# A change to a kernel

A Trainium2 kernel in raw Bass for eight cores. Each change is traced through the code before it is run; then its result is given, and at the end why.

## The inputs

From the reference program:

~~~python
D_MODEL = 1024
BATCH = 1
SEQ = 2048
DEPTH = 1
HEAD_DIM = 64
N_HEADS_A = 8
N_KV_HEADS_A = 2
GROUP_A = N_HEADS_A // N_KV_HEADS_A
N_HEADS_B = 8
WINDOW_A = 128
DILATED_PATTERNS = ((128, 1), (512, 4), (2048, 16))
ROPE_THETA = 500000.0
ROPE_DIM = HEAD_DIM // 4
D_FF = 4 * D_MODEL
BLOCK = 128
EPS = 1e-6
WIDTH_QA = N_HEADS_A * HEAD_DIM
WIDTH_KA = N_KV_HEADS_A * HEAD_DIM
WIDTH_B = N_HEADS_B * HEAD_DIM
MIX_WIDTH = WIDTH_QA + WIDTH_B
PROJ_WIDTH = WIDTH_QA + 2 * WIDTH_KA + 3 * WIDTH_B
SPLITS = (WIDTH_QA,
          WIDTH_QA + WIDTH_KA,
          WIDTH_QA + 2 * WIDTH_KA,
          WIDTH_QA + 2 * WIDTH_KA + WIDTH_B,
          WIDTH_QA + 2 * WIDTH_KA + 2 * WIDTH_B)
kernel_name = "hymba_swa_sink_dilated_hybrid"
_drawn_inputs = setup_inputs
def setup_inputs(seed: int = 0) -> dict:
    key = jax.random.key(seed)
    ks = jax.random.split(key, 14)
    f32 = jnp.float32
    x = jax.random.normal(ks[0], (BATCH, SEQ, D_MODEL), f32)
    offsets = jax.random.randint(ks[1], (BATCH, 1), 0, 4096, dtype=jnp.int32)
    positions = offsets + jnp.arange(SEQ, dtype=jnp.int32)[None, :]
    gain = lambda k, n: 1.0 + 0.1 * jax.random.normal(k, (DEPTH, n), f32)
    return {
        "x": x,
        "positions": positions,
        "attn_norm_gain": gain(ks[2], D_MODEL),
        "w_in": jax.random.normal(ks[3], (DEPTH, D_MODEL, PROJ_WIDTH), f32) * D_MODEL ** -0.5,
        "q_norm_a": gain(ks[4], HEAD_DIM),
        "k_norm_a": gain(ks[5], HEAD_DIM),
        "sinks_a": 0.5 * jax.random.normal(ks[6], (DEPTH, N_HEADS_A), f32),
        "q_norm_b": gain(ks[7], HEAD_DIM),
        "k_norm_b": gain(ks[8], HEAD_DIM),
        "w_out": jax.random.normal(ks[9], (DEPTH, MIX_WIDTH, D_MODEL), f32) * MIX_WIDTH ** -0.5,
        "mlp_norm_gain": gain(ks[10], D_MODEL),
        "w_up": jax.random.normal(ks[11], (DEPTH, D_MODEL, D_FF), f32) * D_MODEL ** -0.5,
        "w_down": jax.random.normal(ks[12], (DEPTH, D_FF, D_MODEL), f32) * D_FF ** -0.5,
    }
def setup_inputs(seed=0):
    import zlib
    import numpy as np
    out = dict(_drawn_inputs(seed))
    spreads = {}
    factors = {'q_norm_a': 5.175, 'k_norm_a': 4.576, 'sinks_a': 64.0, 'q_norm_b': 6.0, 'k_norm_b': 6.687}
    for name, (base, spread) in spreads.items():
        noise = np.random.default_rng([zlib.crc32(name.encode()), seed]).standard_normal(out[name].shape)
        drawn = base * np.exp(spread * noise) if base else spread * noise
        out[name] = __import__('jax').numpy.asarray(drawn.astype(out[name].dtype))
    for name, factor in factors.items():
        out[name] = (out[name] * factor).astype(out[name].dtype)
    return out
~~~

## The kernel

This version passes the check below. Parts that the changes do not touch are left out, as marked.

~~~python
from contextlib import ExitStack
import concourse.bass as bass
from concourse import mybir
P = 128
F32 = mybir.dt.float32
F32R = mybir.dt.float32r
BF16 = mybir.dt.bfloat16
I32 = mybir.dt.int32
ALU = mybir.AluOpType
ACT = mybir.ActivationFunctionType
AX = mybir.AxisListType
HD = 64
# ... lines 13 to 15 left out
EPS = 1e-6
# ... lines 17 to 22 left out
CORES = 8
SPAN, QUERY_SPANS = 128, 4
# ... lines 25 to 31 stand in the diff
TOK = Q_TILES * P
FAR = (5, 6, 7, 8)
KEYS_B = tuple(FAR + (9, 10) + tuple(range(g + 1)) + (2 + g, 3 + g) for g in range(Q_TILES))
KEYS_A = tuple(tuple(range(g + 1)) + (2 + g, 3 + g) for g in range(Q_TILES))
# ... lines 36 to 38 left out
NORMS = 3
DENS = 4
SLOTS = 4
STAGES_1, STAGES_2 = 3, 4
BLOCKS = 4
IN_PIECES = 2 + 4 * UNITS
OUT_PIECES = (HEADS_A + HEADS_B) * HD // P
# ... lines 46 to 52 stand in the diff
OUT_ORDER = tuple(m for first, end in MIX_PARTS for m in range(first, end))
def wait(eng, sem, count):
    if count > 0:
        eng.wait_ge(sem, count)
# ... lines 57 to 65 left out
def keys_of(gi):
    _, group, _, g = item(gi)
    return (KEYS_B if group == "b" else KEYS_A)[g]
def score_pieces(gi):
    _, group, _, g = item(gi)
# ... lines 71 to 73 left out
CHUNKS_A = LOCAL_TILES
CHUNKS_U = Q_TILES + TILES
CHUNKS = CHUNKS_A + CHUNKS_U * UNITS
def chunk(c):
# ... lines 78 to 94 left out
    before = (w if w < IN_PIECES else w - OUT_PIECES) - SLOTS
# ... lines 96 to 99 left out
GROUPS = [("k_a", 0, 0, 3), ("k_a", 0, 3, 2)]
# ... lines 101 to 109 left out
    kind, u, t0, nt = GROUPS[n]
# ... lines 111 to 113 left out
def attention_beats(gis):
# ... lines 115 to 120 left out
    for n, (gi, k) in enumerate(blocks):
        at, last = gis.index(gi), k == len(in_blocks(keys_of(gi))) - 1
# ... lines 123 to 136 left out
    for n, beat in enumerate(beats[ahead:]):
        gaps[first + n * (last - first + 1) // (len(beats) - ahead)] += beat
# ... lines 139 to 173 stand in the diff
            g[15] += turn_group("k_a", 0, 3)
            g[17] += turn_group("q", 0, 0, 1)
# ... lines 176 to 187 left out
        for at, group in norms.items():
# ... lines 189 to 216 left out
    for k, beat in enumerate(beats):
# ... lines 218 to 226 left out
        elif k > scored and len(out[1]) > 1:
            tail.append(out[1].pop(0))
    tail += out[1][:-1] + [("turn_m", 1, 2), ("turn_h", 0, 0), ("turn_h", 0, 1)]
    tail += [out[1][-1], ("h", 1), ("up", 0), ("turn_h", 1, 0), ("turn_h", 1, 1), ("up", 1)]
# ... lines 231 to 237 stand in the diff
    ROW_B = [P * len(KEYS_B[g]) for g in range(Q_TILES)]
    FAR_W = P * len(FAR)
    FIRST, REST = slice(0, D // 2), slice(D // 2, D)
    NEAR_W = [r - FAR_W for r in ROW_B]
    steps = schedule()
    use = turn_uses(steps)
    mlp_pieces = mlp_order(w_up.shape[0])
    with ExitStack() as ctx:
        def sb(name, shape, dt=F32):
            return ctx.enter_context(nc.sbuf_tensor(name, shape, dt))
        def sem(name):
            return ctx.enter_context(nc.semaphore(name))
        def psum(name, shape):
            return ctx.enter_context(nc.psum_tensor(name, shape, F32))
        stage = sb("w_stage", [P, STAGES_1, D])
        mix = sb("mix", [P, Q_TILES, D])
        kT_b = sb("kT_b", [P, 2, TILES * P], F32R)
# ... lines 255 to 260 stand in the diff
        far = sb("far_mask_rows", [P, FAR_W], BF16)
        near = sb("near_mask_rows", [P, sum(NEAR_W)])
        a_rows = sb("a_mask_rows", [P, a_mask.shape[1]], BF16)
        probs = [sb(f"probs{k}", [P, max(ROW_B)]) for k in range(PROBS)]
        pT = sb("probsT", [P, 2, BLOCKS * P])
        raw = h[:].rearrange("p t (s d) -> p (t s) d", d=HD)
# ... lines 267 to 272 stand in the diff
        posf = sb("posf", [P, TILES])
        frq = sb("frq", [P, ROPE_HALF])
# ... lines 275 to 282 stand in the diff
        den = sb("den", [P, DENS])
# ... lines 284 to 294 stand in the diff
        w_landed = [sem(f"w_landed{b}") for b in range(STAGES_1)]
        w_hi_done, w_lo_done = sem("w_hi_done"), sem("w_lo_done")
        x_begun, w_begun = sem("x_begun"), [sem(f"w_begun{w}") for w in range(2)]
# ... lines 298 to 303 stand in the diff
        g_sq_done, g_var_done, g_ln_done, g_root_done = (sem(f"g_{k}_done") for k in ("sq", "var", "ln", "root"))
        g_link, pool_link, qk_ready = sem("g_link"), sem("pool_link"), sem("qk_ready")
        t_done, t_hi_done = sem("t_done"), sem("t_hi_done")
        t_free = [sem(f"t_free{b}") for b in range(2)]
        s_done, s_read = sem("s_done"), sem("s_read")
        sink_in, exp_done = sem("sink_in"), sem("exp_done")
        pv_done, den_done, o_read = sem("pv_done"), sem("den_done"), sem("o_read")
        out_done, own_landed, h_ready, hg_ready = sem("out_done"), sem("own_landed"), sem("h_ready"), sem("hg_ready")
# ... lines 312 to 319 left out
        hi_seq = {s: k for k, s in enumerate(s for s in use if s[0] != "turn_p")}
        p_turns = [s[1:] for s in use if s[0] == "turn_p"]
        p_slot = {s: k % 2 for k, s in enumerate(p_turns)}
        previous_p = {s: p_turns[k - 2] for k, s in enumerate(p_turns) if k >= 2}
# ... lines 324 to 331 stand in the diff
            tu = use[s]
            eng.wait_ge(t_free[tu % 2], tu // 2 + 1)
        def x_tile(j):
            return probs[j % X_RING][:, 0:D]
        def last_turn(gi):
            return use["turn_p", gi, len(in_blocks(keys_of(gi))) - 1]
        def x_batch(t):
            return next(b for b, (first, end) in enumerate(X_BATCHES) if first <= t < end)
# ... lines 340 to 343 left out
        def scaled(w, cols):
            blocks = stage[:, w % STAGES_1, cols].rearrange("p (k n) -> p k n", n=P)
            k0, k1 = cols.start // P, cols.stop // P
# ... lines 347 to 354 left out
        def pairs(n, b):
            kind, _, t0, nt = GROUPS[n]
            return [raw_slot(kind, t0 + t) + 2 * b for t in range(nt)]
        def qk_parts(n, b):
            kind, _, t0, nt = GROUPS[n]
            own = (slice(0, HD), slice(HD, P))
            out = []
            for e in range(2):
                if kind == "q":
                    hi, lo = (qT[:, 2 * b + e, part, :] for part in range(2))
                    out.append((own[e], [hi[own[e], :], hi[own[1 - e], :]], [lo[own[e], :], lo[own[1 - e], :]]))
                else:
                    keys = (kT_b if kind == "k_b" else kT_a)[:, e, t0 * P:(t0 + nt) * P]
                    out.append((own[e], [keys[own[e], :]], [keys[own[1 - e], :]]))
# ... lines 369 to 377 stand in the diff
            return room[:, MIX_TILES[s[1]], first:end, :]
        def split_blocks(s):
            blocks = BLOCKS
# ... lines 381 to 393 left out
        def neg_mask(gi, k):
            _, group, _, g = item(gi)
# ... lines 396 to 403 left out
        @block.sync
# ... lines 405 to 412 stand in the diff
                sp.dma_start(stage[:, w % STAGES_1, :], source(w)).then_inc(w_landed[w % STAGES_1], 16)
            sp.dma_start(pos[:], positions).then_inc(pos_landed, 16)
            sp.dma_start(attn_gains[:], attn_gain).then_inc(gain_landed, 16)
            for cols, x_sem, w_sems in ((FIRST, x_begun, w_begun), (REST, x_landed[0], w_landed)):
                for w in range(2):
                    sp.dma_start(stage[:, w, cols], w_in[w][:, cols]).then_inc(w_sems[w], 16)
                sp.dma_start(x_tile(0)[:, cols], x[0][:, cols]).then_inc(x_sem, 16)
            load_x(1)
# ... lines 421 to 446 stand in the diff
                load_w(w)
        @block.scalar
        def _(act):
            nc.scalar.preload_act_table_set("trig_and_small")
            def rope():
# ... lines 452 to 454 left out
            def tables():
                nc.scalar.preload_act_table_set("natural_log_exp_and_others")
            def begin_piece(w):
                act.wait_ge(begun_scaled, w + 1)
                nc.scalar.activation(place(w)[0][:, FIRST], stage[:, w, FIRST], ACT.Copy).then_inc(w_hi_begun, 1)
            def round_piece(w):
                cols = REST if w < 2 else slice(0, D)
# ... lines 462 to 464 left out
                    act.wait_ge(w_scaled, w + 1)
# ... lines 466 to 477 stand in the diff
                nc.scalar.activation(x_ln[:, cols], x_var[:, cols], ACT.Ln).then_inc(x_ln_done, 1)
                act.wait_ge(x_ln_done, b + 1)
                nc.scalar.activation(x_root[:, cols], x_ln[:, cols], ACT.Exp, scale=-0.5).then_inc(x_root_done, 1)
            def split(*s):
                act.wait_ge(t_done, use[s] + 1)
                nc.scalar.activation(split_target(s, xT_hi), split_blocks(s), ACT.Copy).then_inc(t_hi_done, 1)
            def read_chunk(c):
                kind, u, t = chunk(c)
                act.wait_ge(proj_done, c + 1)
                act.wait_ge(x_inv_done, x_batch(t) + 1)
                width = 4 if kind == "q" else 2
                if kind != "kv_a" and u:
                    n = next(n for n, g in enumerate(GROUPS) if g[0] == ("q" if kind == "q" else "k_b")
                             and g[1] == u - 1 and g[2] <= t < g[2] + g[3])
                    for b in range(2 if kind == "q" else 1):
                        act.wait_ge(t_done, use["turn_qk", n, b] + 1)
                elif kind == "kv_b" and raw_slot("k_b", t) >= RAW_KA:
                    act.wait_ge(t_done, use["turn_qk", GROUP_AT["k_a", 0, 3], 0] + 1)
                first = raw_slot({"q": "q", "kv_b": "k_b", "kv_a": "k_a"}[kind], t)
                nc.scalar.activation(raw[:, first:first + width, :],
                                     proj_ps[:, c % 2, 0:width * HD].rearrange("p (h d) -> p h d", d=HD), ACT.Copy,
                                     scale=x_inv[:, t:t + 1]).then_inc(raw_out, 1)
            def norm_root(n):
# ... lines 501 to 504 left out
                nc.scalar.activation(g_root[:, n % NORMS, 0:heads], g_ln[:, n % NORMS, 0:heads], ACT.Exp,
                                     scale=-0.5).then_inc(g_root_done, 1)
# ... lines 507 to 512 stand in the diff
                ins.then_inc(t_hi_done, 1)
            def exp(gi):
# ... lines 515 to 521 left out
                wait(act, o_read, gi - DENS + 1)
                nc.scalar.activation(row, row, ACT.Exp, scale=-1.0, bias=neg_max[:, gi % PROBS, last:last + 1],
                                     accum_out=den[:, gi % DENS:gi % DENS + 1]).then_inc(exp_done, 1)
            def turn_p(gi, k):
                tu = use["turn_p", gi, k]
                if tu % 2 == 0:
                    blocks = len(in_blocks(keys_of(gi))[k])
                    act.wait_ge(t_done, tu + 1)
# ... lines 530 to 536 stand in the diff
                    does[s[0]](*s[1:])
                elif s in hi_seq:
                    split(*s)
        @block.gpsimd
# ... lines 541 to 546 stand in the diff
                ins.then_inc(pool_link, 1)
                pool.wait_ge(pool_link, links[0])
            def scale_piece(w):
                if w >= IN_PIECES:
                    return
                pool.wait_ge(w_landed[w % STAGES_1], 16 * (w // STAGES_1 + 1))
# ... lines 553 to 558 stand in the diff
                heads = nt * per
                first = raw_slot(kind, t0)
# ... lines 561 to 564 left out
                wait(pool, qk_ready, n)
                var, root, inv, tmp = (t[:, n % NORMS, 0:heads] for t in (g_var, g_root, g_inv, g_tmp))
# ... lines 567 to 586 left out
                link(nc.gpsimd.tensor_tensor(x2s, x2, s_t, ALU.mult))
                nc.gpsimd.tensor_tensor(x1, x1, c_t, ALU.mult)
                link(nc.gpsimd.tensor_tensor(x2, x2, c_t, ALU.mult))
# ... lines 590 to 596 stand in the diff
        @block.vector
        def _(dve):
# ... lines 599 to 603 left out
            def angles(c):
# ... lines 605 to 612 left out
                if c in (2, 3):
                    magic = 1.5 * 2.0 ** 23
                    scale = {2: 4096.0, 3: 1.0}[c]
# ... lines 616 to 619 left out
                if c == 4:
                    rope_step(nc.vector.tensor_scalar(turns[:], ang[:], -1.0, None, ALU.mult))
                    rope_step(nc.vector.tensor_tensor(turns[:], turns[:], ang[:], ALU.max))
                    nc.vector.tensor_scalar(cos[:], turns[:], -1.0, TWO_PI / 4, ALU.mult, ALU.add).then_inc(rope_dve, 1)
# ... lines 624 to 628 left out
            def scale_begun(w):
# ... lines 630 to 632 left out
                nc.vector.tensor_tensor(blocks, blocks, by, ALU.mult).then_inc(begun_scaled, 1)
            def begin_piece(w):
                hi, lo = place(w)
# ... lines 636 to 638 left out
            def split_piece(w):
                hi, lo = place(w)
                cols = REST if w < 2 else slice(0, D)
# ... lines 642 to 652 stand in the diff
                nc.vector.scalar_tensor_tensor(x_inv[:, cols], x_tm2[:, cols], 1.5, root, ALU.add, ALU.mult) \
                    .then_inc(x_inv_done, 1)
            def split(*s):
                dve.wait_ge(t_hi_done, hi_seq[s] + 1)
                nc.vector.tensor_tensor(split_target(s, xT_lo), split_blocks(s), split_target(s, xT_hi).bitcast(F32),
                                        ALU.subtract).then_inc(t_free[use[s] % 2], 1)
            def read_chunk(c):
# ... lines 660 to 663 left out
                dve.wait_ge(x_inv_done, x_batch(t) + 1)
# ... lines 665 to 667 left out
            def constants():
# ... lines 669 to 673 left out
                nc.vector.tensor_scalar(neg_sink[:], neg_sink[:], -1.0, None, ALU.mult).then_inc(consts_ready, 1)
            def norm(n):
                heads = GROUPS[n][3] * (4 if GROUPS[n][0] == "q" else 2)
                ss, var = (t[:, n % NORMS, 0:heads] for t in (g_ss, g_var))
                kind, _, t0, _ = GROUPS[n]
# ... lines 679 to 681 left out
                wait(dve, g_link, n)
                wait(dve, qk_ready, n - NORMS + 1)
                if n == 0:
                    dve.wait_ge(rope_done, 1)
                nc.vector.tensor_tensor(sq[:, 0:heads, :], qk, qk, ALU.mult).then_inc(g_sq_done, 1)
                dve.wait_ge(g_sq_done, n + 1)
                nc.vector.tensor_reduce(ss, sq[:, 0:heads, :], AX.X, ALU.add).then_inc(g_link, 1)
                dve.wait_ge(g_link, n + 1)
                nc.vector.tensor_scalar(var, ss, 1.0 / HD, EPS, ALU.mult, ALU.add).then_inc(g_var_done, 1)
            def turn_qk(n, b):
# ... lines 692 to 696 left out
                ins.then_inc(t_free[use[s] % 2], 1)
            def least(gi, k):
                u, group, e, g = item(gi)
                head = 2 * u + e
                row, best = probs[gi % PROBS], neg_max[:, gi % PROBS, :]
# ... lines 702 to 709 stand in the diff
                    width = P * len(KEYS_A[g])
                    nc.vector.tensor_copy(row[:, width:width + 1], neg_sink[:, head:head + 1]).then_inc(sink_in, 1)
                widths = [w for _, w in pieces_by_run(gi)]
                col, width = sum(widths[:k]), widths[k]
                sp = scores_before[gi] + k
                dve.wait_ge(s_done, sp + 1)
                if k:
                    dve.wait_ge(s_read, sp)
# ... lines 718 to 720 left out
                nc.vector.tensor_tensor_reduce(row[:, col:col + width], s_ps[:, sp % 2, 0:width], neg_mask(gi, k),
                                               1.0, start, ALU.add, ALU.min, best[:, k:k + 1]).then_inc(s_read, 1)
            def turn_p(gi, k):
                tu = use["turn_p", gi, k]
                if tu % 2 == 1:
                    blocks = len(in_blocks(keys_of(gi))[k])
                    dve.wait_ge(t_done, tu + 1)
# ... lines 728 to 730 left out
            def values(gi, k):
# ... lines 732 to 735 left out
                inv = den_inv[:, gi % 2:gi % 2 + 1]
                dve.wait_ge(pv_done, values_seq["values", gi, k] + 1)
                nc.vector.reciprocal(inv, den[:, gi % DENS:gi % DENS + 1]).then_inc(den_done, 1)
# ... lines 739 to 741 left out
            def residual(t):
                dve.wait_ge(own_landed, 16 * (Q_TILES + 1))
                for c in range(D // 512):
                    dve.wait_ge(out_done, D // 512 * t + c + 1)
                    cols = slice(512 * c, 512 * (c + 1))
                    nc.vector.tensor_tensor(h[:, t, cols], acc[t][:, c], h[:, t, cols], ALU.add).then_inc(h_ready, 1)
# ... lines 748 to 754 stand in the diff
                    does[s[0]](*s[1:])
                elif s in hi_seq:
                    split(*s)
        @block.tensor
        def _(pe):
            for _ in range(WARM_UP):
                nc.tensor.transpose(o_ps[:, 0, 0:P], ident[:], ident[:])
            def turn(s, rows, first, blocks):
                tu = use[s]
                wait(pe, t_free[tu % 2], tu // 2)
# ... lines 765 to 776 stand in the diff
                group, u = (("b", last - 1), ("a", last), ("b", last))[part]
                pe.wait_ge(o_read, items(u, group)[3 if part == 0 else 2 * t + 1] + 1)
                turn(("turn_m", t, part), mix[:, t, :], first, end - first)
# ... lines 780 to 782 left out
            def project(c, half):
# ... lines 784 to 787 left out
                elif half == 0 or c == 0:
                    pe.wait_ge(w_lo_done, w + 2)
# ... lines 790 to 797 stand in the diff
                for k in range(half * KT // 2, (half + 1) * KT // 2):
                    nc.tensor.matmul(out, xT_hi[:, t, k, :], hi[:, :, k, :], start=(k == 0), stop=False)
                    nc.tensor.matmul(out, xT_hi[:, t, k, :], lo[:, :, k, :], start=False, stop=False)
# ... lines 801 to 803 left out
            def turn_qk(n, b):
                pe.wait_ge(qk_ready, n + 1)
                tu = use["turn_qk", n, b]
                wait(pe, t_free[tu % 2], tu // 2)
# ... lines 808 to 810 left out
                ins.then_inc(t_done, 1)
            def score(gi, k):
# ... lines 813 to 823 left out
                sp = scores_before[gi] + k
# ... lines 825 to 830 left out
            def turn_p(gi, k):
# ... lines 832 to 846 left out
            def project_out(t, m):
# ... lines 848 to 855 left out
                hi, lo = (r[:, MIX_TILES[t], m, :] for r in (xT_hi, xT_lo))
                wh, wl = place(IN_PIECES + m)
                for c in range(D // 512):
                    cols = slice(512 * c, 512 * (c + 1))
# ... lines 860 to 864 left out
            def first_hidden(f):
                pe.wait_ge(w_lo_done, IN_PIECES + OUT_PIECES + f + 1)
                for b in range(2):
                    freed(pe, ("turn_h", 0, b))
# ... lines 869 to 875 stand in the diff
                if s[0] in does:
                    does[s[0]](*s[1:])
# ... lines 878 to 880 left out
def up_products(nc, out, weights, slot, rows, first_tile, tiles):
    w_hi, w_lo = (t[:, slot, :].rearrange("p (k n) -> p k n", n=P) for t in weights)
    rows_hi, rows_lo = (t[:, first_tile:first_tile + tiles, :, :] for t in rows)
    KT = w_hi.shape[1]
# ... lines 885 to 894 left out
def mlp_phase(nc, w_up, w_down, out, w_hi, w_lo, xT_hi, xT_lo, h, acc, up_ps):
    D = w_down.shape[2]
# ... lines 897 to 900 left out
    with ExitStack() as ctx:
        def sb(name, shape, dt=F32):
            return ctx.enter_context(nc.sbuf_tensor(name, shape, dt))
        def sem(name):
            return ctx.enter_context(nc.semaphore(name))
        stage = sb("w_stage2", [P, STAGES_2, D])
        y = sb("y", [P, Q_TILES, D])
        ss, var, root_sq = (sb(f"h_{k}", [P, Q_TILES]) for k in ("ss", "var", "root_sq"))
        relu = sb("relu", [P, 2, TOK])
        hid = sb("hidden", [P, 2, TOK])
        hid_hi, hid_lo = (sb(f"hidden_{k}", [P, 2, TOK], F32R) for k in ("hi", "lo"))
# ... lines 912 to 960 left out
        def _(dve):
            def split_piece(n):
# ... lines 963 to 984 left out
            for t in range(Q_TILES):
                dve.wait_ge(rows_done, Q_TILES * (F - 1) + t + 1)
                for c in range(OC):
                    cols = slice(512 * c, 512 * (c + 1))
                    nc.vector.scalar_tensor_tensor(y[:, t, cols], acc[t][:, c], root_sq[:, t:t + 1], h[:, t, cols],
                                                   ALU.mult, ALU.add).then_inc(y_ready, 1)
        @block.tensor
        def _(pe):
            for n, (kind, f) in enumerate(order):
                slot = (IN_PIECES + n) % SLOTS
                wait(pe, w_lo_done, n - EARLY_MLP + 1)
                if kind == "up":
                    wait(pe, relu_done, f - 1)
# ... lines 998 to 1001 left out
                else:
                    pe.wait_ge(hid_lo_done, f + 1)
                    hi, lo = hid_hi[:, f % 2, :], hid_lo[:, f % 2, :]
                    for t in range(Q_TILES):
                        tok = hidden_columns(t)
                        for stat, w, begins, ends in ((hi, w_hi, f == 0, False), (hi, w_lo, False, False),
                                                      (lo, w_hi, False, f == F - 1)):
                            for c in range(OC):
# ... lines 1010 to 1016 stand in the diff
        def sb(name, shape, dt=F32):
            return ctx.enter_context(nc.sbuf_tensor(name, shape, dt))
        ident = sb("ident", [P, P])
        w_hi, w_lo = sb("w_hi", [P, SLOTS, D], F32R), sb("w_lo", [P, SLOTS, D], F32R)
        xT_hi, xT_lo = sb("xT_hi", [P, TILES, D // P, P], F32R), sb("xT_lo", [P, TILES, D // P, P], F32R)
        h = sb("own_rows", [P, Q_TILES, D])
        proj_ps = ctx.enter_context(nc.psum_tensor("proj_ps", [P, 2, 512], F32))
        s_ps = ctx.enter_context(nc.psum_tensor("s_ps", [P, 2, 512], F32))
        up_ps = ctx.enter_context(nc.psum_tensor("up_ps", [P, 2, 512], F32))
        with ExitStack() as first:
            cleared = first.enter_context(nc.semaphore("cleared"))
            block = first.enter_context(nc.Block())
            @block.gpsimd
            def _(pool):
                nc.gpsimd.memset(ident[:], 0.0).then_inc(cleared, 1)
# ... lines 1032 to 1038 stand in the diff
def core_times(core):
    start, residues = SPAN * QUERY_SPANS * (core // 2), core % 2
    times = []
    for spans in TILE_SPANS:
        for span, own in spans:
# ... lines 1044 to 1066 left out
def kernel(x, positions, attn_norm_gain, w_in, q_norm_a, k_norm_a, sinks_a, q_norm_b, k_norm_b, w_out,
# ... lines 1068 to 1072 left out
    x, positions = np.asarray(x), np.asarray(positions)
    batch, seq, d_model = x.shape
    kt = d_model // P
# ... lines 1076 to 1097 left out
    for core in range(CORES):
        times = core_times(core)
        inside = np.asarray(times) >= 0
        x_core = np.zeros((len(times), d_model), x.dtype)
        pos_core = np.zeros(len(times), positions.dtype)
        x_core[inside] = x[0][np.asarray(times)[inside]]
# ... lines 1104 to 1110 stand in the diff
            "near_mask_in": near,
# ... lines 1112 to 1118 stand in the diff
    nc = bacc.Bacc("TRN2", target_bir_lowering=False, num_devices=CORES, dynamic_dma_scratch_size=1024)
    args = [nc.dram_tensor(name, a.shape, mb.dt.from_np(a.dtype), kind="ExternalInput").ap()
# ... lines 1121 to 1125 left out
    for core in range(CORES):
        layer[rows[core]] = results.results[core]["layer_out"]
    return layer.reshape(batch, seq, d_model)
~~~

## The check

Each version is built for the chip and then run in the instruction-level simulator with its race detector on. The run must end, and the outputs must be finite and agree with the reference within bounds. A version can fail by a data race, a semaphore race, a deadlock, NaN or inf, wrong values, a read of memory that it has not written, or a refusal by the build. The simulator fills memory that was never written with NaN and refuses most reads of bytes that still belong to an earlier tile. The race detector takes semaphore waits and drains, with what follows from them, as order. Queue order serves between TensorE's matmuls and transposes, except in the row-tile case below; on another engine it does not order a compute instruction's write after an earlier compute instruction's read, whatever the distance. It also counts as data races, when nothing orders them, two engines on one PSUM bank and 32-partition quadrant, reads included; two matmuls from different row tiles of one tiling mode into one bank and quadrant; and two Pool instructions in which different Q7 cores both read or both write the same 16 partitions, the cores being counted from each operand's start partition. A wait on an engine's compute instruction covers its earlier compute instructions. Most reads of SBUF or PSUM bytes last written under another tensor's name are refused, padding included.

## Change 1, to the kernel above

~~~diff
--- before.py
+++ after.py
@@ -25,7 +25,7 @@
 Q_TILES = 2
 TILES = 11
 LOCAL_TILES = 5
-WARM_UP = 30
+WARM_UP = 60
 TILE_SPANS = (((12, True), (13, True)), ((14, True), (15, True)), ((11, False), (11, True)),
               ((13, False), (12, False)), ((14, False), (15, False))) + tuple(
                   ((2 * t, True), (2 * t + 1, True)) for t in range(6))
@@ -46,7 +46,7 @@
 EARLY_MLP = 4
 PIECES_1 = IN_PIECES + OUT_PIECES + EARLY_MLP
 X_RING = 3
-X_BATCHES = ((0, 2), (2, 4), (4, 6), (6, 9), (9, TILES))
+X_BATCHES = ((0, 1), (1, 3), (3, 5), (5, 8), (8, TILES))
 MIX_TILES = (8, 9)
 ROW_TILES = (10, 9)
 MIX_PARTS = ((4, 7), (0, 4), (7, 8))
@@ -139,35 +139,30 @@
 def turn_group(kind, u, t0, b=0):
     return [("turn_qk", GROUP_AT[kind, u, t0], b)]
 def schedule():
-    def turn_x(j):
-        return [("turn_x", j, 0), ("turn_x", j, 1)]
-    steps = [("weigh", w) for w in range(6)] + [("tables",)]
-    steps += [("scale", 0), ("scale", 1), ("begin", 0), ("begin", 1)] + turn_x(0) + [("chunk", 0, 0)]
-    steps += [("piece", 0), ("piece", 1), ("squares", 0)] + turn_x(1) + [("chunk", 0, 1), ("squares", 1)]
-    steps += turn_x(2) + [("squares", 2), ("x_inv", 0), ("read", 0)]
-    for c in range(1, CHUNKS_A):
-        steps += [("chunk", c, 0)] + turn_x(c + 2)
-        if c in (2, 3):
-            steps += [("piece", c), ("chunk", c, 1), ("read", c), ("squares", c + 2)]
-        else:
-            steps += [("squares", c + 2), ("chunk", c, 1), ("read", c)]
-        if c in (1, 3):
-            steps.append(("x_inv", (c + 1) // 2))
-        steps.append(("angles", c))
-        if c == 4:
-            steps.append(("constants",))
+    def take_x(j):
+        return [("x_split", j, 1), ("squares", j), ("sum", j)]
+    steps = [("weigh", 0), ("weigh", 1), ("tables",), ("scale", 0), ("scale", 1), ("begin", 0), ("begin", 1)]
+    steps += [("x_split", 0, 0), ("chunk", 0, 0), ("piece", 0), ("piece", 1)] + take_x(0) + [("chunk", 0, 1)]
+    steps += take_x(1) + [("ss", 0), ("x_inv", 0), ("read", 0)]
+    steps += [("chunk", 1, 0)] + take_x(2) + [("angles", 1), ("chunk", 1, 1), ("ss", 1), ("ss", 2), ("weigh", 2)]
+    steps += [("x_inv", 1), ("chunk", 2, 0), ("read", 1)] + take_x(3) + [("angles", 2), ("piece", 2), ("chunk", 2, 1)]
+    steps += [("read", 2), ("weigh", 3), ("chunk", 3, 0)] + take_x(4) + [("angles", 3), ("piece", 3), ("chunk", 3, 1)]
+    steps += [("ss", 3), ("ss", 4), ("x_inv", 2), ("weigh", 4), ("chunk", 4, 0), ("read", 3), ("angles", 4), ("weigh", 5)]
+    steps += [("chunk", 4, 1), ("read", 4)]
     halves = 2 * CHUNKS_U
     gaps = [[[] for _ in range(halves)] for _ in range(UNITS)]
     for u in range(UNITS):
         g = gaps[u]
         norms = {9 if u == 0 else 6: ("q", u, 0), 13: ("k_b", u, 0), 21: ("k_b", u, 4)}
         if u == 0:
-            for k in range(4):
-                g[2 * k + 1] += turn_x(7 + k) + [("squares", 7 + k)]
+            for k in range(TILES - CHUNKS_A):
+                g[2 * k + 3] += take_x(CHUNKS_A + k)
+                g[2 * k + 6].append(("ss", CHUNKS_A + k))
             g[0].append(("piece", 4))
+            g[1].append(("constants",))
             g[2] += [("piece", 5), ("rope",), ("tables",)]
-            g[4].append(("x_inv", 3))
-            g[8].append(("x_inv", 4))
+            g[11].append(("x_inv", 3))
+            g[17].append(("x_inv", 4))
             g[11] += [("weigh", 6), ("weigh", 7)]
             norms |= {5: ("k_a", 0, 0), 7: ("k_a", 0, 3)}
             g[12] += turn_group("k_a", 0, 0)
@@ -231,7 +226,7 @@
     return steps + tail
 def turn_uses(steps):
     return {s: n for n, s in enumerate(s for s in steps if s[0].startswith("turn_"))}
-def split_phase(nc, x, positions, attn_gain, w_in, w_out, mlp_gain, w_up, w_down, head_gains, sinks, far_mask,
+def split_phase(nc, x, own, positions, attn_gain, w_in, w_out, mlp_gain, w_up, w_down, head_gains, sinks, far_mask,
                 near_mask, a_mask, ident, w_hi, w_lo, xT_hi, xT_lo, h, proj_ps, s_ps, up_ps):
     D = x.shape[2]
     KT = D // P
@@ -255,6 +250,8 @@
         with nc.sbuf_tensor("mlp_gain_row", [P, D], F32) as room:
             mlp_gain_row = room[:]
         kT_a = sb("kT_a", [P, KV_A, LOCAL_TILES * P], F32R)
+        with nc.sbuf_tensor("x_squares", [P, 2, D], F32) as room:
+            x_sq = room[:]
         qT = sb("qT", [P, 4, 2, TOK], F32R)
         v_b = sb("v_b", [P, 2, TILES, P])
         v_a = sb("v_a", [P, LOCAL_TILES, P])
@@ -267,6 +264,8 @@
         sq = sb("squares", [P, 8, HD])
         last_out = slice(HEADS_A * HD + 2 * (UNITS - 1) * HD, HEADS_A * HD + 2 * UNITS * HD)
         rot = [mix[:, t, last_out] for t in range(Q_TILES)]
+        x_sums = sb("x_sums", [P, 2, P])
+        ones = sb("ones", [P, 1])
         cos = sb("cos", [P, TILES, ROPE_HALF])
         sin = sb("sin", [P, TILES, ROPE_HALF])
         pos = sb("pos", [P, TILES], I32)
@@ -275,8 +274,8 @@
         attn_gains = sb("attn_gains", [P, KT])
         gains = sb("head_gain_rows", [P, 4, HD])
         neg_sink = sb("neg_sink", [P, HEADS_A])
-        x_ss, x_var, x_ln, x_root, x_inv, x_tmp, x_tm2 = (
-            sb(f"x_{k}", [P, TILES]) for k in ("ss", "var", "ln", "root", "inv", "tmp", "tm2"))
+        x_var, x_ln, x_root, x_inv, x_tmp, x_tm2 = (
+            sb(f"x_{k}", [P, TILES]) for k in ("var", "ln", "root", "inv", "tmp", "tm2"))
         g_ss, g_var, g_ln, g_root, g_inv, g_tmp = (sb(f"g_{k}", [P, NORMS, 8]) for k in
                                                    ("ss", "var", "ln", "root", "inv", "tmp"))
         neg_max = sb("neg_max", [P, PROBS, 3])
@@ -284,11 +283,11 @@
         den_inv = sb("den_inv", [P, 2])
         turns = sq[:].rearrange("p h d -> p (h d)")[:, 0:TILES * ROPE_HALF].rearrange("p (t d) -> p t d", d=ROPE_HALF)
         masks_raw = v_b[:, 0, :, :].rearrange("p t n -> p (t n)")[:, 0:FAR_W + a_mask.shape[1]]
-        junk = pT[:].rearrange("p b n -> p (b n)")
         hg = (v_b[:, 0, 0:KT, :].rearrange("p t n -> p (t n)"), probs[0][:, 0:D])
         acc = (proj_ps, s_ps)
         t_ps = psum("t_ps", [P, 2, BLOCKS, P])
         o_ps = up_ps
+        ss_ps = up_ps[:, 1, 0:TILES]
         pos_landed, freqs_set, gain_landed, const_landed = sem("pos_landed"), sem("freqs_set"), sem("gain_landed"), sem("const_landed")
         rope_link, rope_dve, rope_done = sem("rope_link"), sem("rope_dve"), sem("rope_done")
         consts_ready = sem("consts_ready")
@@ -298,6 +297,8 @@
         begun_scaled, w_scaled = sem("begun_scaled"), sem("w_scaled")
         w_hi_begun, w_lo_begun = sem("w_hi_begun"), sem("w_lo_begun")
         x_landed = [sem(f"x_landed{b}") for b in range(X_RING)]
+        x_hi_begun, x_lo_begun, x_hi_done, x_lo_done = (sem(f"x_{k}") for k in ("hi_begun", "lo_begun", "hi_done", "lo_done"))
+        x_sq_done, x_sum_done, ones_set = sem("x_sq_done"), sem("x_sum_done"), sem("ones_set")
         x_sumsq, x_var_done, x_ln_done, x_root_done = (sem(f"x_{k}_done") for k in ("sumsq", "var", "ln", "root"))
         x_link, x_inv_done = sem("x_link"), sem("x_inv_done")
         proj_done, raw_out, v_out = sem("proj_done"), sem("raw_out"), sem("v_out")
@@ -324,8 +325,6 @@
         def pT_free(eng, gi, k):
             if (gi, k) in previous_p:
                 eng.wait_ge(pv_done, values_seq[("values",) + previous_p[gi, k]] + 1)
-            else:
-                eng.wait_ge(x_sumsq, TILES)
         def kv_chunks(c):
             return sum(chunk(k)[0] != "q" for k in range(c))
         def freed(eng, s):
@@ -369,9 +368,11 @@
             return out
         def qk_rows(s, rows):
             return t_ps[rows, use[s] % 2, 0:len(pairs(*s[1:])), :].rearrange("p t q -> p (t q)")
+        def x_part(j, part):
+            k0 = KT // 2 * part if j == 0 else 0
+            k1 = KT // 2 * (part + 1) if j == 0 else KT
+            return x_tile(j)[:, k0 * P:k1 * P].rearrange("p (k n) -> p k n", n=P), xT_hi[:, j, k0:k1, :], xT_lo[:, j, k0:k1, :]
         def split_target(s, room):
-            if s[0] == "turn_x":
-                return room[:, s[1], 4 * s[2]:4 * s[2] + 4, :]
             if s[0] == "turn_h":
                 return room[:, ROW_TILES[s[1]], 4 * s[2]:4 * s[2] + 4, :]
             first, end = MIX_PARTS[s[2]]
@@ -405,8 +406,8 @@
         def _(sp):
             def load_x(j):
                 if j >= X_RING:
-                    sp.wait_ge(x_sumsq, j - X_RING + 1)
-                    sp.wait_ge(t_done, use["turn_x", j - X_RING, 1] + 1)
+                    sp.wait_ge(x_sq_done, j - X_RING + 1)
+                    sp.wait_ge(x_lo_done, j - X_RING + 1)
                 sp.dma_start(x_tile(j), x[j]).then_inc(x_landed[j % X_RING], 16)
             def load_w(w):
                 wait(sp, w_lo_done, w - STAGES_1 + 1)
@@ -421,26 +422,23 @@
             load_x(2)
             load_w(2)
             load_x(3)
+            load_w(3)
             load_x(4)
-            load_x(5)
-            load_w(3)
             for g, row in enumerate(head_gains):
                 sp.dma_start(gains[:, g, :], row.to_broadcast([P, HD])).then_inc(const_landed, 16)
             sp.dma_start(neg_sink[:], sinks.to_broadcast([P, HEADS_A])).then_inc(const_landed, 16)
             sp.dma_start(masks_raw[:, 0:FAR_W], far_mask).then_inc(const_landed, 16)
             sp.dma_start(masks_raw[:, FAR_W:], a_mask).then_inc(const_landed, 16)
-            load_x(6)
             load_w(4)
-            load_x(7)
             load_w(5)
-            for j in range(8, TILES):
+            for j in range(CHUNKS_A, TILES):
                 load_x(j)
             sp.dma_start(near[:], near_mask).then_inc(const_landed, 16)
             for w in range(6, PIECES_1):
                 if w == PIECES_1 - 2:
                     sp.wait_ge(t_done, use["turn_qk", GROUP_AT["k_b", UNITS - 1, 8], 0] + 1)
                     for t in range(Q_TILES):
-                        sp.dma_start(h[:, t, :], x[t]).then_inc(own_landed, 16)
+                        sp.dma_start(h[:, t, :], own[t]).then_inc(own_landed, 16)
                     last = items(UNITS - 1, "a")[-1]
                     sp.wait_ge(s_done, scores_before[last] + len(score_pieces(last)))
                     sp.dma_start(mlp_gain_row, mlp_gain.to_broadcast([P, D])).then_inc(own_landed, 16)
@@ -466,12 +464,16 @@
                 else:
                     act.wait_ge(w_landed[w % STAGES_1], 16 * (w // STAGES_1 + 1))
                 nc.scalar.activation(place(w)[0][:, cols], stage[:, w % STAGES_1, cols], ACT.Copy).then_inc(w_hi_done, 1)
-            def sum_squares(j):
-                act.wait_ge(x_landed[j % X_RING], 16 * (j // X_RING + 1))
-                if j == 0:
+            def x_split(j, part):
+                at, hi, _ = x_part(j, part)
+                if part == 0:
                     act.wait_ge(x_begun, 16)
-                wait(act, x_sumsq, j)
-                nc.scalar.activation(junk, x_tile(j), ACT.Square, accum_out=x_ss[:, j:j + 1]).then_inc(x_sumsq, 1)
+                else:
+                    act.wait_ge(x_landed[j % X_RING], 16 * (j // X_RING + 1))
+                nc.scalar.activation(hi, at, ACT.Copy).then_inc(x_hi_done if part else x_hi_begun, 1)
+            def squares(j):
+                wait(act, x_sum_done, j - 1)
+                nc.scalar.activation(x_sq[:, j % 2, :], x_tile(j), ACT.Square).then_inc(x_sq_done, 1)
             def x_root_of(b):
                 cols = slice(*X_BATCHES[b])
                 act.wait_ge(x_var_done, b + 1)
@@ -507,6 +509,8 @@
             def turn_qk(n, b):
                 s = ("turn_qk", n, b)
                 act.wait_ge(t_done, use[s] + 1)
+                if GROUPS[n][:2] == ("q", 0):
+                    act.wait_ge(x_sum_done, TILES)
                 for rows, rounded, _ in qk_parts(n, b):
                     for out in rounded:
                         ins = nc.scalar.activation(out, qk_rows(s, rows), ACT.Copy)
@@ -530,7 +534,7 @@
                     pT_free(act, gi, k)
                     nc.scalar.activation(pT[:, p_slot[gi, k], 0:blocks * P], t_ps[:, 0, 0:blocks, :].rearrange("p t q -> p (t q)"),
                                          ACT.Copy).then_inc(t_free[0], 1)
-            does = {"begin": begin_piece, "piece": round_piece, "squares": sum_squares, "x_inv": x_root_of, "rope": rope, "tables": tables, "read": read_chunk,
+            does = {"begin": begin_piece, "piece": round_piece, "x_split": x_split, "squares": squares, "x_inv": x_root_of, "rope": rope, "tables": tables, "read": read_chunk,
                     "norm_root": norm_root, "turn_qk": turn_qk, "exp": exp, "turn_p": turn_p}
             for s in steps:
                 if s[0] in does:
@@ -541,6 +545,7 @@
         def _(pool):
             for k in range(ROPE_HALF):
                 nc.gpsimd.memset(frq[:, k:k + 1], ROPE_THETA ** (-k / ROPE_HALF)).then_inc(freqs_set, 1)
+            nc.gpsimd.memset(ones[:], 1.0).then_inc(ones_set, 1)
             links = [0]
             def link(ins):
                 links[0] += 1
@@ -553,6 +558,15 @@
                 pool.wait_ge(gain_landed, 16)
                 blocks, by = scaled(w, REST if w < 2 else slice(0, D))
                 nc.gpsimd.tensor_tensor(blocks, blocks, by, ALU.mult).then_inc(w_scaled, 1)
+            def sum_squares(j):
+                if j >= CHUNKS_A:
+                    return
+                sq = x_sq[:, j % 2, :]
+                pool.wait_ge(x_sq_done, j + 1)
+                link(nc.gpsimd.tensor_tensor(sq[:, 0:4 * P], sq[:, 0:4 * P], sq[:, 4 * P:8 * P], ALU.add))
+                link(nc.gpsimd.tensor_tensor(sq[:, 0:2 * P], sq[:, 0:2 * P], sq[:, 2 * P:4 * P], ALU.add))
+                wait(pool, x_sumsq, j - 1)
+                nc.gpsimd.tensor_tensor(x_sums[:, j % 2, :], sq[:, 0:P], sq[:, P:2 * P], ALU.add).then_inc(x_sum_done, 1)
             def norm(n):
                 kind, _, t0, nt = GROUPS[n]
                 per = 4 if kind == "q" else 2
@@ -590,7 +604,7 @@
                 nc.gpsimd.tensor_tensor(x1, x1, x2s, ALU.subtract)
                 ins = nc.gpsimd.tensor_tensor(x2, x2, x1s, ALU.add)
                 ins.then_inc(qk_ready, 1)
-            does = {"weigh": scale_piece, "norm_root": norm}
+            does = {"weigh": scale_piece, "sum": sum_squares, "norm_root": norm}
             for s in steps:
                 if s[0] in does:
                     does[s[0]](*s[1:])
@@ -642,11 +656,23 @@
                 dve.wait_ge(w_hi_done, w + 1)
                 nc.vector.tensor_tensor(lo[:, cols], stage[:, w % STAGES_1, cols], hi[:, cols].bitcast(F32), ALU.subtract) \
                     .then_inc(w_lo_done, 1)
+            def x_split(j, part):
+                at, hi, lo = x_part(j, part)
+                dve.wait_ge(x_hi_done if part else x_hi_begun, j + 1)
+                nc.vector.tensor_tensor(lo, at, hi.bitcast(F32), ALU.subtract).then_inc(x_lo_done if part else x_lo_begun, 1)
+            def sum_squares(j):
+                if j < CHUNKS_A:
+                    return
+                dve.wait_ge(x_sq_done, j + 1)
+                dve.wait_ge(x_sum_done, j)
+                dve.wait_ge(x_sumsq, j - 1)
+                nc.vector.tensor_reduce(x_sums[:, j % 2, :], x_sq[:, j % 2, :].rearrange("p (k n) -> p n k", n=P), AX.X,
+                                        ALU.add).then_inc(x_sum_done, 1)
             def x_inverse(b):
                 cols = slice(*X_BATCHES[b])
                 var, root = x_var[:, cols], x_root[:, cols]
                 dve.wait_ge(x_sumsq, X_BATCHES[b][1])
-                nc.vector.tensor_scalar(var, x_ss[:, cols], 1.0 / D, EPS, ALU.mult, ALU.add).then_inc(x_var_done, 1)
+                nc.vector.tensor_scalar(var, ss_ps[:, cols], 1.0 / D, EPS, ALU.mult, ALU.add).then_inc(x_var_done, 1)
                 dve.wait_ge(x_root_done, b + 1)
                 x_step(nc.vector.tensor_tensor(x_tmp[:, cols], root, root, ALU.mult))
                 x_step(nc.vector.scalar_tensor_tensor(x_tm2[:, cols], x_tmp[:, cols], -0.5, var, ALU.mult, ALU.mult))
@@ -702,8 +728,8 @@
                 if gi == 0:
                     dve.wait_ge(const_landed, 16 * 8)
                     dve.wait_ge(consts_ready, 1)
-                    dve.wait_ge(x_sumsq, TILES)
-                    dve.wait_ge(t_done, use["turn_x", TILES - 1, 1] + 1)
+                    dve.wait_ge(x_sq_done, TILES)
+                    dve.wait_ge(x_lo_done, TILES)
                 if k == 0 and gi >= PROBS:
                     dve.wait_ge(t_done, last_turn(gi - PROBS) + 1)
                 if group == "a":
@@ -748,7 +774,7 @@
                     dve.wait_ge(h_ready, D // 512 * t + c + 1)
                     nc.vector.tensor_tensor(hg[t][:, cols], h[:, t, cols], mlp_gain_row[:, cols], ALU.mult) \
                         .then_inc(hg_ready, 1)
-            does = {"angles": angles, "scale": scale_begun, "begin": begin_piece, "piece": split_piece, "x_inv": x_inverse, "read": read_chunk, "constants": constants, "norm": norm,
+            does = {"angles": angles, "x_split": x_split, "sum": sum_squares, "scale": scale_begun, "begin": begin_piece, "piece": split_piece, "x_inv": x_inverse, "read": read_chunk, "constants": constants, "norm": norm,
                     "turn_qk": turn_qk, "score": least, "turn_p": turn_p, "values": values, "h": residual}
             for s in steps:
                 if s[0] in does:
@@ -765,12 +791,10 @@
                 for k in range(blocks):
                     ins = nc.tensor.transpose(t_ps[:, tu % 2, k, :], rows[:, (first + k) * P:(first + k + 1) * P], ident[:])
                 ins.then_inc(t_done, 1)
-            def turn_x(j, b):
-                if j == 0 and b == 0:
-                    pe.wait_ge(x_begun, 16)
-                else:
-                    pe.wait_ge(x_landed[j % X_RING], 16 * (j // X_RING + 1))
-                turn(("turn_x", j, b), x_tile(j), BLOCKS * b, BLOCKS)
+            def sum_of_squares(j):
+                pe.wait_ge(x_sum_done, j + 1)
+                pe.wait_ge(ones_set, 1)
+                nc.tensor.matmul(ss_ps[:, j:j + 1], x_sums[:, j % 2, :], ones[:], start=True, stop=True).then_inc(x_sumsq, 1)
             def turn_m(t, part):
                 first, end = MIX_PARTS[part]
                 last = UNITS - 1
@@ -790,8 +814,10 @@
                 if half == 0:
                     wait(pe, raw_out, c - 1)
                     wait(pe, v_out, kv_chunks(c - 1))
-                if kind == "kv_a" or (kind == "kv_b" and u == 0 and t >= CHUNKS_A):
-                    freed(pe, ("turn_x", t, half))
+                if c == 0 and half == 0:
+                    pe.wait_ge(x_lo_begun, 1)
+                elif kind == "kv_a" or (kind == "kv_b" and u == 0 and t >= CHUNKS_A):
+                    pe.wait_ge(x_lo_done, t + 1)
                 out = proj_ps[:, c % 2, 0:2 * P]
                 slot = w % SLOTS
                 hi, lo = (t_[:, slot:slot + 2, :].rearrange("p s (k n) -> p s k n", n=P) for t_ in (w_hi, w_lo))
@@ -869,7 +895,7 @@
                 pe.wait_ge(o_read, n_items)
                 up_products(nc, up_ps[:, f % 2, hidden_columns(0)], (w_hi, w_lo), ring_slot(IN_PIECES + OUT_PIECES + f),
                             (xT_hi, xT_lo), ROW_TILES[0], 1)
-            does = {"turn_x": turn_x, "chunk": project, "turn_qk": turn_qk, "score": score, "turn_p": turn_p,
+            does = {"ss": sum_of_squares, "chunk": project, "turn_qk": turn_qk, "score": score, "turn_p": turn_p,
                     "values": values, "turn_m": turn_m, "out": project_out, "turn_h": turn_h,
                     "up": first_hidden}
             for s in steps:
@@ -1010,7 +1036,7 @@
                                 ins = nc.tensor.matmul(acc[t][:, c], stat[:, tok], w[:, slot, 512 * c:512 * (c + 1)],
                                                        start=begins, stop=ends)
                         ins.then_inc(rows_done, 1)
-def hybrid_decoder_layer(nc, x, positions, attn_gain, w_in, q_gain_b, q_gain_a, k_gain_b, k_gain_a, sinks,
+def hybrid_decoder_layer(nc, x, own, positions, attn_gain, w_in, q_gain_b, q_gain_a, k_gain_b, k_gain_a, sinks,
                          far_mask, near_mask, a_mask, w_out, mlp_gain, w_up, w_down, out):
     D = x.shape[2]
     with ExitStack() as ctx:
@@ -1032,7 +1058,7 @@
                 pool.wait_ge(cleared, 1)
                 pool.affine_select(out=ident[:], in_=ident[:], compare_op=ALU.not_equal, fill=1.0, base=0,
                                    pattern=[[-1, P]], channel_multiplier=1)
-        split_phase(nc, x, positions, attn_gain, w_in, w_out, mlp_gain, w_up, w_down,
+        split_phase(nc, x, own, positions, attn_gain, w_in, w_out, mlp_gain, w_up, w_down,
                     (q_gain_b, q_gain_a, k_gain_b, k_gain_a), sinks, far_mask, near_mask, a_mask, ident, w_hi, w_lo,
                     xT_hi, xT_lo, h, proj_ps, s_ps, up_ps)
         mlp_phase(nc, w_up, w_down, out, w_hi, w_lo, xT_hi, xT_lo, h, (proj_ps, s_ps), up_ps)
@@ -1104,7 +1130,8 @@
         pos_core[inside] = positions[0][np.asarray(times)[inside]]
         far, near, a = neg_masks(times)
         in_maps.append({
-            "x_in": x_core.reshape(TILES, P, d_model),
+            "x_in": x_core.reshape(TILES, P, kt, P).transpose(0, 3, 2, 1).reshape(TILES, P, d_model),
+            "own_in": x_core[:TOK].reshape(Q_TILES, P, d_model),
             "positions_in": pos_core.reshape(TILES, P).T,
             **shared,
             "far_mask_in": far,
@@ -1112,7 +1139,7 @@
             "a_mask_in": a,
         })
         rows.append(times[:TOK])
-    names = ("x_in", "positions_in", "attn_gain_in", "w_in_in", "q_gain_b_in", "q_gain_a_in", "k_gain_b_in",
+    names = ("x_in", "own_in", "positions_in", "attn_gain_in", "w_in_in", "q_gain_b_in", "q_gain_a_in", "k_gain_b_in",
              "k_gain_a_in", "sinks_in", "far_mask_in", "near_mask_in", "a_mask_in", "w_out_in", "mlp_gain_in", "w_up_in",
              "w_down_in")
     in_maps = [{name: np.ascontiguousarray(m[name]) for name in names} for m in in_maps]
~~~

### Trace

1. Hunks in order.
   - `WARM_UP` goes from 30 to 60; `X_BATCHES` becomes (0,1),(1,3),(3,5),(5,8),(8,11).
   - `schedule()` drops `turn_x` and adds `x_split`, `sum`, `ss`; `x_inv` 3 and 4 move to gaps 11 and 17, and `constants` moves to gap 1.
   - `own` is a new argument.
   - `x_squares` [P,2,D] is opened and closed just before `qT`. `x_sums` [P,2,P] and `ones` [P,1] are new. `x_ss` and `junk` go.
   - `ss_ps = up_ps[:, 1, 0:TILES]` is a PSUM view. New semaphores cover x hi/lo, squares, sums and ones.
   - `pT_free` loses its `x_sumsq` branch; `split_target` loses `turn_x`.
   - SP: new load guards, new order, and `h` is loaded from `own`.
   - ACT: `x_split`, `squares`, and a wait in `turn_qk`.
   - Pool: `ones` memset and `sum_squares` for j<5.
   - DVE: `x_split`, `sum_squares` for j>=5, and `x_inverse` reads `ss_ps`.
   - PE: `sum_of_squares`; `project` waits on `x_lo_*`.
   - Host: x is sent transposed, and `own_in` is added.

2. Layout. Host x is (tile, token, k, feature) transposed to (tile, feature, k, token), so partition = feature in block and free = k*128+token. `xT_hi[:, j, k, :]` is feature by token, as the products need. `own_in` holds the first 256 rows untransposed for `h`, which matches the former `x[t]`. Values close here.

3. x ring of three. `load_x(3)` waits `x_sq_done` 1 and `x_lo_done` 1. The readers of `x_tile(0)` are the ACT split and squares and the DVE subtract. `x_sq_done` covers earlier ACT work, and `x_lo_done` 1 covers both DVE parts of tile 0. For j=10 the counts are 8 and 8. No PE reader remains. The scores at gi=0 wait for 11 and 11 before overwriting `probs`. This is ordered.

4. `x_sq` slots. ACT `squares(j)` waits `x_sum_done` j-1: for j=2 it needs 1, the sum that read slot 0. For j=10 it needs 9, so sum 8 is done. Pool links its two in-place folds, and the third add waits through the link. Its output slot j%2 waits `x_sumsq` j-1, so matmul j-2 has read it. DVE at j=5 waits `x_sum_done` 5, all five Pool increments, before adding its own, so the two incrementing engines are in sequence.

5. Does `x_squares` alias live data? It takes 8 KiB, and `qT` takes 4*2*256*4 = 8 KiB at the released address. The first `qT` writers are the ACT copies of ("q", 0), and they wait `x_sum_done` 11, after every sum. `take_x(10)` sits in gap 13, before the `q` turns, and its own needs are `x_sumsq` 9, supplied by ("ss", 8) in gap 12. The alias is guarded and makes no cycle.

6. The matmul for ss: stationary `x_sums[:, j%2, :]` [128,128] fp32, moving `ones` [128,1], output `ss_ps[:, j:j+1]`. It sums features per token. `start=True` clears bits in the bank but, as the Trainium skill's PSUM page states, leaves data of the other columns. Earlier columns survive. `ones` is set by Pool and waited for. The warm-ups write `o_ps[:, 0]`, the other bank.

7. Who else uses bank 1 of `up_ps` meanwhile? DVE reads `ss_ps[:, cols]` in `x_inverse(b)` after `x_sumsq >= X_BATCHES[b][1]`. PE writes the next column of the same bank, on all four quadrants. The PSUM page says any two engines on one bank and quadrant collide, even at different columns. So each `ss` following a batch must be ordered after the DVE `x_var` instruction. PE never waits `x_var_done` in the printed lines, so an indirect chain is needed.

8. Batch 0: DVE reads column 0 after `x_sumsq` 1. The next writer is ("ss", 1), which waits `x_sum_done` 2. That is Pool sum 1, which waits `x_sq_done` 2, ACT `squares(1)`. The schedule has `take_x(1)` before ("ss", 0) and ("x_inv", 0), so ACT squares 1 precedes `x_root_of(0)` and does not depend on the DVE read. Pool's `wait(pool, x_sumsq, 0)` is skipped.

9. PE's other waits before ("ss", 1): chunk(1,0) and chunk(1,1). `raw_out` c-1 = 0 is skipped. `v_out` for `kv_chunks(0)` = 0 is skipped. `x_lo_done` 2 comes from DVE `x_split(1,1)`, in `take_x(1)`, ahead of x_inv 0 on DVE. `w_lo_done` covers pieces 0 and 1, also ahead. Lines 784 to 787 are left out; the printed `elif` after them belongs to the weight-piece waits. Nothing printed puts the read before this write, and the read waits only for 1, so the write is not before it either.

10. Batch 1 for contrast: the next writer is ("ss", 3), needing `squares(3)`, which ACT issues after `x_root_of(1)` and hence after `x_var_done` 2. Ordered. Batch 2: `squares(5)` in gap 3 likewise follows x_inv 2. Ordered.

11. Batch 3: x_inv 3 sits in gap 11. ("ss", 8) is in gap 12 and waits `x_sum_done` 9, from DVE sum 8 in gap 9, before x_inv 3 on every engine. Squares 8 does not wait for it. The gap 12 turn of `k_a` is appended after ("ss", 8). The chunk at gap 12 is c=11, with `raw_out` 10, about reads of chunks up to 9, earlier than the batch 3 root. A second unordered pair is likely here. Batch 4 has no later `ss`.

12. Other ends. SP order: `load_w(3)` needs `w_lo_done` 1, `load_x(4)` needs tile 1 finished, `load_w(5)` needs piece 2; each is supplied by earlier steps, so no cycle appears. Removing the `pT_free` branch matches removing `junk`. The 60 warm-ups change only time. The `constants` move has its deciding lines left out.

13. Weighing: data flow, rings, alias and progress hold. The fault met first is the PSUM bank shared by DVE's read of `ss_ps[:, 0:1]` and PE's write of column 1, with no wait between them in either direction; batch 3 repeats it. In time the two chunk halves may separate them, but a detector that takes waits and drains, with what follows from them, as order, and not time, should report it. The forecast is a data race on that bank.

Verdict before the run: it fails with a data race (chance of passing: 21 in 100).

### Result

The version failed with a data race.

~~~text
PsumBankConflict: PSUM bank conflict (core 0): PE WRITE(up_ps) and the earlier DVE READ(up_ps) both use PSUM bank 5, partitions 0-31, and nothing orders them: the earlier instruction is DVE instruction #10 and engine PE is only synchronized with DVE instructions through #9.
Prior Instruction I-1469 : DVE TensorScalarPtr wait:S[x_sumsq_done]>=1 out=[dt.float32@x_var_set:[[11, 128], [1, 1]]] in=[dt.float32@up_ps_set+512:[[1024, 128], [1, 1]], 0.0009765625, 0.000001] op0=AluOpType.mult reverse0=False op1=AluOpType.add reverse1=False apply_transpose=False is_tensor_scalar_addr=False is_scalar_tensor_tensor=False is_tensor_tensor_scan=False negate_second_output=False  update:S[x_var_done]++1
Current Instruction I-2602 :  PE Matmult wait:S[ones_set]>=1 out=[dt.float32@up_ps_set+513:[[1024, 128], [1, 1]]] in=[dt.float32@ones_set:[[1, 128], [1, 1]], dt.float32@x_sums_set+128:[[256, 128], [1, 128]]] start_tensor_calc=True stop_tensor_calc=True tile_size=(128, 128) tile_position=(0, 0)  update:S[x_sumsq_done]++1
~~~

## Trying a fix

Steps 7 to 9 found this fault. DVE #10 is batch 0's `x_var` read of column 512 in bank 5; PE's write of column 513 is `ss` 1, with PE synchronized only through #9. Every `ss` after a batch must wait for `x_var_done`, including step 11's pair.

~~~diff
--- before.py
+++ after.py
@@ -795,4 +795,5 @@
                 pe.wait_ge(x_sum_done, j + 1)
                 pe.wait_ge(ones_set, 1)
+                wait(pe, x_var_done, sum(end <= j for _, end in X_BATCHES))
                 nc.tensor.matmul(ss_ps[:, j:j + 1], x_sums[:, j % 2, :], ones[:], start=True, stop=True).then_inc(x_sumsq, 1)
             def turn_m(t, part):
~~~

The new counts are 1, 2, 3 and 4 from `ss` 1, 3, 5 and 8 on, so each batch's PSUM read finishes before the next column is written. Each `x_inv` stands earlier in `schedule()` and needs only earlier sums, so no cycle should form. The remaining risk is a hidden second fault, such as the moved `constants` against left-out reads of `v_b`; progress and the `qT` alias recount cleanly. Chance of passing: 82 in 100.

The patched version passed the check.

The run confirms that the added wait cures the reported pair; the patched version was not run on a chip. "Every `ss` after a batch must wait" is too wide: by step 10, `("ss", 3)` and `("ss", 5)` were already ordered through ACT. Step 11's pair was not tested alone. The patch keeps the whole change and adds one wait on PE.

## Why change 1 failed

The deciding rule is in the check's text and in the Trainium skill's PSUM page: two engines on one bank and quadrant collide, even at different columns. Before the change ACT's `accum_out` put the sums in `x_ss` in SBUF, so they shared no PSUM bank.

On a chip the PSUM page reports an error status and mostly wrong data for colliding readers if the accesses overlap. Chunk 1 makes that unlikely here, but no wait excludes it (not run).

The trace in hindsight. The forecast before the first run was right, and for the reported pair. Step 7 named the shared bank. Steps 8 and 9 decided it, and step 10's contrast holds.

Step 9 met left-out lines in `project`; the message settles that they add no order for this pair. Step 11's second pair, the batch 3 read against `("ss", 8)`, rests partly on left-out lines and remains likely, not run; step 13's "batch 3 repeats it" states it more firmly than that. In the patched version the wait covers it: at j=8 four batches have ended, so PE waits for `x_var_done` 4, batch 3's read. The pass also settles the `constants` move that step 12 left open, for the simulator only.

To carry over. When per-tile sums are gathered as columns of one PSUM bank and read in batches, check that each PE write that the batch's read does not wait for is ordered against that read, by a direct wait or through another engine, though the columns differ.
